# A change to a kernel

A Trainium2 kernel in Tile. Each change is traced through the code before it is run; then its result is given, and at the end why.

## The inputs

From the reference program:

~~~python
D_MODEL = 1024
BATCH = 1
SEQ = 512
DEPTH = 2
N_A_LAYERS = DEPTH // 2
N_B_LAYERS = DEPTH - N_A_LAYERS
HEAD_DIM = 64
MIX_WIDTH = D_MODEL
MEM_HEADS = 4
MEM_WIDTH = MEM_HEADS * HEAD_DIM
N_MEM = 256
LRU_WIDTH = MIX_WIDTH - MEM_WIDTH
LRU_BLOCKS = 6
LRU_BLOCK = LRU_WIDTH // LRU_BLOCKS
CONV_WIDTH = 4
LRU_C = 8.0
SWA_Q_HEADS = (MIX_WIDTH - MEM_WIDTH) // HEAD_DIM
SWA_KV_HEADS = 4
SWA_GROUP = SWA_Q_HEADS // SWA_KV_HEADS
KV_WIDTH = SWA_KV_HEADS * HEAD_DIM
WINDOW = 128
BLOCK = 128
ROPE_DIM = HEAD_DIM // 4
ROPE_THETA = 500000.0
D_FF = -(-8 * D_MODEL // (3 * 256)) * 256
A_IN_WIDTH = 2 * LRU_WIDTH + MEM_WIDTH
B_IN_WIDTH = SWA_Q_HEADS * HEAD_DIM + MEM_WIDTH
EPS = 1e-6
NEG_INF = -1e30
DEPTH_2 = 1
GRID_W = 64
CTX_LEN = 256
D_MIX = D_MODEL
D_MLSTM = D_MIX // 2
MLSTM_HEADS = 4
MLSTM_DH = D_MLSTM // MLSTM_HEADS
QKV_BLOCK = 4
N_QKV_BLOCKS = D_MLSTM // QKV_BLOCK
CONV_K = 3
CHUNK = 128
D_FOURIER = D_MIX - D_MLSTM
FOURIER_GROUPS = 4
N_EXPERT_GROUPS = 4
def setup_inputs(seed=0):
    out = dict(first_inputs(seed))
    for name, value in second_inputs(seed + 1).items():
        if name != "x":
            out[name + "_2"] = value
    return out
def setup_inputs(seed=0):
    import zlib
    import numpy as np
    out = dict(_drawn_inputs(seed))
    spreads = {}
    factors = {'b_gate_r': 4.741,
     'b_gate_i': 3.34,
     'sinks': 3.397,
     'ctx_2': 2.859,
     'b_ada_2': 3.359,
     'g_pre_mix_2': 3.141,
     'g_post_mix_2': 3.848,
     'g_post_ffn_2': 8.0,
     'conv_b_2': 4.97,
     'mlstm_norm_w_2': 7.524,
     'mlstm_skip_2': 8.0,
     'b_router_group_2': 4.276,
     'b_router_expert_2': 8.0}
    for name, (base, spread) in spreads.items():
        noise = np.random.default_rng([zlib.crc32(name.encode()), seed]).standard_normal(out[name].shape)
        drawn = base * np.exp(spread * noise) if base else spread * noise
        out[name] = jnp.asarray(drawn.astype(out[name].dtype))
    for name, factor in factors.items():
        out[name] = (out[name] * factor).astype(out[name].dtype)
    return out
~~~

## The kernel

This version passes the check below. Parts that the changes do not touch are left out, as marked.

~~~python
import math
import numpy as np
import concourse.bass as bass
import concourse.tile as tile
from concourse import mybir
F32 = mybir.dt.float32
F32R = mybir.dt.float32r
I32 = mybir.dt.int32
AF = mybir.ActivationFunctionType
ALU = mybir.AluOpType
AX = mybir.AxisListType
PSUM = bass.MemoryType.PSUM
DRAM = bass.MemoryType.DRAM
P = 128
T = 512
D = 1024
NM = 256
DFF = 2816
EPS = 1e-6
NEG = -1e30
FFN_PARTS = [(0, 8), (8, 7), (15, 7)]
HEAD_ORDER = [0, 3, 1, 4, 2, 5, 6, 9, 7, 10, 8, 11]
Q_PERM = np.concatenate([np.arange(h * 64, h * 64 + 64) for h in HEAD_ORDER])
def _cols(v):
    return np.ascontiguousarray(v.reshape(-1, P).T)
def _feat(x):
    n = x.shape[0]
    return np.ascontiguousarray(x.T.reshape(-1, P, n).transpose(1, 0, 2))
def _wchunks(w, width=256):
    k, m = w.shape
    return np.ascontiguousarray(w.reshape(k // P, P, m // width, width).transpose(2, 1, 0, 3))
VEC = {}
CST = {}
CS1 = {}
CS2 = {}
NE = 16
ORDER_F = [0, 1, 2, 3, 4, 5]
ORDER_B = [1, 0, 5, 4, 3, 2]
def _pack(parts, table):
    at = 0
    out = []
    for name, a in parts:
        table[name] = (at, a.shape[1])
        at += a.shape[1]
        out.append(a)
    return np.ascontiguousarray(np.concatenate(out, 1))
def _consts():
# ... lines 48 to 52 left out
    C = np.ones((P, T), f)
    S = np.zeros((P, T), f)
# ... lines 55 to 77 left out
    def blk(x):
        return x.reshape(4, P, T).transpose(1, 0, 2).reshape(P, 4 * T).astype(f)
# ... lines 80 to 92 left out
def _consts3():
    f = np.float32
    m = np.arange(P)
    lt = (m[:, None] < m[None, :]).astype(f)
    io = np.broadcast_to(np.arange(4, dtype=f), (P, 4))
    eb = np.broadcast_to((np.arange(NE) * T).astype(f), (P, NE))
    return np.ascontiguousarray(np.concatenate([lt, io, eb], 1))
def _sincos():
    f = np.float32
    q = D // 4
    freq = (f(1.0) / (f(10000.0) ** (np.arange(q, dtype=f) / f(q)))).astype(f)
    rows, cols = T // 64, 64
    r = np.arange(rows, dtype=f)[:, None] * freq
    c = np.arange(cols, dtype=f)[:, None] * freq
    er = np.concatenate([np.sin(r), np.cos(r)], -1)
    ec = np.concatenate([np.sin(c), np.cos(c)], -1)
    emb = np.concatenate([np.broadcast_to(er[:, None], (rows, cols, D // 2)),
                          np.broadcast_to(ec[None], (rows, cols, D // 2))], -1)
    return emb.reshape(T, D).astype(f)
def _bdiag(w):
    out = np.zeros((4, P, P), w.dtype)
    w = w.reshape(4, 32, 4, 4)
    for b in range(32):
        out[:, 4 * b:4 * b + 4, 4 * b:4 * b + 4] = w[:, b]
    return np.ascontiguousarray(out.transpose(1, 0, 2))
def prep(i):
# ... lines 119 to 188 left out
    a["b_rt"] = np.ascontiguousarray(np.concatenate([i["b_router_group_2"][0], i["b_router_expert_2"][0]])[None])
    g = i["w_gate_2"][0].reshape(NE, 8, P, T)
    u = i["w_up_2"][0].reshape(NE, 8, P, T)
    a["w_gu"] = np.ascontiguousarray(np.concatenate([g, u], 3).transpose(0, 2, 1, 3))
    a["w_dn"] = np.ascontiguousarray(i["w_down_2"][0].reshape(NE, 4, P, D).transpose(0, 2, 1, 3))
    tab = D + np.arange(NE * T, dtype=np.int32)
    a["tab0"] = np.ascontiguousarray(tab.reshape(NE * T, 1))
    a["dest"] = np.ascontiguousarray(
        (np.arange(T, dtype=np.int32).reshape(4, P).T[:, :, None] * 2 + np.arange(2, dtype=np.int32)).reshape(P, 8))
    return a
class Kern:
    def __init__(self, tc, I, O, tap=None):
        self.tc, self.nc, self.I, self.O = tc, tc.nc, I, O
        self.tapf = tap
        self.fake = None
    def tap(self, name, ap):
        if self.tapf and name in self.O:
            self.nc.sync.dma_start(self.O[name], ap)
    def v(self, name):
        s, n = VEC[name]
        return self.vec[:, s:s + n]
    def c(self, name):
        if name in CST:
            s, n = CST[name]
            return self.cst[:, s:s + n]
        s, n = CS1[name]
        return self.cst1[:, s:s + n]
    def X1(self, shape, dt=F32):
        return self.px.tile([P, *shape], dt, name="X1")
    def split(self, hi, lo, src, scale=None):
        nc = self.nc
        if scale is None:
            nc.scalar.copy(hi, src)
            nc.vector.tensor_sub(lo, src, hi.bitcast(F32))
        else:
            nc.scalar.activation(hi, src, AF.Copy, scale=scale)
            nc.vector.scalar_tensor_tensor(lo, src, scale, hi.bitcast(F32), op0=ALU.mult, op1=ALU.subtract)
    def mm3(self, ps, wh, wl, xh, xl, start, stop):
        mm = self.nc.tensor.matmul
        mm(ps, lhsT=wh, rhs=xh, start=start, stop=False)
        mm(ps, lhsT=wh, rhs=xl, start=False, stop=False)
        mm(ps, lhsT=wl, rhs=xh, start=False, stop=stop)
    def wload(self, src, K, gain=None):
        nc = self.nc
        raw = self.pw.tile([P, K, 256], F32, name="wraw", bufs=self.rawb)
        nc.sync.dma_start(raw, src)
        out = []
        for k0 in range(0, K, 4):
            n = min(4, K - k0)
            hi = self.pw.tile([P, 4, 256], F32R, name="whi", bufs=self.wbufs)
            lo = self.pw.tile([P, 4, 256], F32R, name="wlo", bufs=self.wbufs)
            if gain is None:
                self.split(hi[:, :n], lo[:, :n], raw[:, k0:k0 + n])
            else:
                for k in range(n):
                    self.split(hi[:, k], lo[:, k], raw[:, k0 + k], gain[:, k0 + k:k0 + k + 1])
            out.append((hi, lo))
        return out
    def dense(self, chunks, K, xh, xl, N, evac, first=4, gain=None, order=None):
        M = len(chunks) * 2
# ... lines 249 to 252 left out
        while i < M:
# ... lines 254 to 257 left out
            for m in grp:
                if m // 2 not in loaded:
                    loaded[m // 2] = self.wload(chunks[m // 2], K, gain)
                ps.append(self.pps.tile([P, T], F32, name="mm", bufs=6))
            for k in range(K):
                for m, p in zip(grp, ps):
                    hi, lo = loaded[m // 2][k // 4]
                    o = (m % 2) * P
                    self.mm3(p[:, :N], hi[:, k % 4, o:o + P], lo[:, k % 4, o:o + P], xh[:, k, :N], xl[:, k, :N],
                             k == 0, k == K - 1)
            for m, p in zip(grp, ps):
                evac(m, p[:, :N])
    def rsqrt(self, y, x, w):
        nc = self.nc
        t = self.pt.tile([P, w], I32, name="rs_t", bufs=2)
        a = self.pt.tile([P, w], F32, name="rs_a", bufs=2)
        nc.vector.tensor_scalar(t, x.bitcast(I32), 1, None, op0=ALU.logical_shift_right)
        nc.vector.tensor_scalar(y.bitcast(I32), t, -1.0, 1597463007.0, op0=ALU.mult, op1=ALU.add)
        for _ in range(3):
            nc.vector.tensor_mul(a, y, y)
            nc.vector.scalar_tensor_tensor(a, a, -0.5, x, op0=ALU.mult, op1=ALU.mult)
            nc.vector.scalar_tensor_tensor(y, a, 1.5, y, op0=ALU.add, op1=ALU.mult)
    def rstd_row(self, accs, N, out, dim=D):
        nc = self.nc
        nt = N // P
        ps = self.pps.tile([P, T], F32, name="ax", bufs=2)
# ... lines 284 to 287 left out
        x = self.pt.tile([P, 4], F32, name="rs_x", bufs=2)
        y = self.pt.tile([P, 4], F32, name="rs_y", bufs=2)
        nc.vector.tensor_scalar(x[:, :nt], ps[:, :nt], 1.0 / dim, EPS, op0=ALU.mult, op1=ALU.add)
        self.rsqrt(y[:, :nt], x[:, :nt], nt)
        dg = self.pt.tile([P, 4, P], F32, name="tmp", bufs=self.tb)
        nc.vector.tensor_mul(dg[:, :nt], self.c("ident")[:, None, :].to_broadcast([P, nt, P]),
                             y[:, :nt, None].to_broadcast([P, nt, P]))
        ps2 = self.pps.tile([P, T], F32, name="ax", bufs=2)
        nc.tensor.matmul(ps2[:, :N], lhsT=self.ones, rhs=dg[:, :nt].rearrange("p a b -> p (a b)"), start=True, stop=True)
        nc.scalar.copy(out, ps2[:, :N])
    def tmp(self, n=T):
        t = self.pt.tile([P, T], F32, name="tmp", bufs=self.tb)
        return t[:, :n]
    def sq_acc(self, acc, src, first):
        nc = self.nc
        if first:
            nc.scalar.activation(acc, src, AF.Square)
        else:
            s = self.tmp(acc.shape[-1])
            nc.scalar.activation(s, src, AF.Square)
            nc.gpsimd.tensor_add(acc, acc, s)
    def acc_tile(self, n=T):
        t = self.pt.tile([P, T], F32, name="acc", bufs=2)
        return t[:, :n]
    def row_tile(self, n=T):
        t = self.pt.tile([P, T], F32, name="rrow", bufs=2)
        return t[:, :n]
    def post_norm(self, mix, acc, gain, h, next_gain, last=None):
# ... lines 316 to 319 left out
        if last is None:
            xh = self.p1.tile([P, 8, T], F32R, name="xh")
            xl = self.p1.tile([P, 8, T], F32R, name="xl")
        acc2 = self.acc_tile() if last is None else last
        for c in range(8):
            t = self.tmp()
            nc.vector.scalar_tensor_tensor(t, mix[:, c], gain[:, c:c + 1], rr, op0=ALU.mult, op1=ALU.mult)
            (nc.gpsimd if c % 2 else nc.vector).tensor_add(h[:, c], h[:, c], t)
            if last is None:
                self.split(xh[:, c], xl[:, c], h[:, c], None if next_gain is None else next_gain[:, c:c + 1])
            self.sq_acc(acc2, h[:, c], c == 0)
        if last is not None:
            return acc2
        rr2 = self.row_tile()
        self.rstd_row([acc2], T, rr2)
        return xh, xl, rr2
    def out_proj(self, chunks, yh, yl):
        mix = self.X1([8, T])
        acc = self.acc_tile()
        def evac(m, ps):
            self.sq_acc(acc, ps, m == 0)
            self.nc.vector.tensor_copy(mix[:, m], ps)
        self.dense(chunks, 8, yh, yl, T, evac)
        return mix, acc
    def ffn(self, l, xh, xl, rr):
# ... lines 345 to 348 left out
        for p, (s, n) in enumerate(FFN_PARTS):
            ah = self.p1.tile([P, 8, T], F32R, name="ah")
            al = self.p1.tile([P, 8, T], F32R, name="al")
            gt = {}
            def evac(m, ps):
                j = m // 2
                t = self.tmp()
                if m % 2 == 0:
                    nc.vector.tensor_mul(t, ps, rr)
                    nc.scalar.activation(t, t, AF.Silu)
                    gt[j] = t
                else:
                    nc.vector.tensor_mul(t, ps, rr)
                    (nc.gpsimd if j % 2 else nc.vector).tensor_mul(t, t, gt.pop(j))
                    self.split(ah[:, j], al[:, j], t)
# ... lines 364 to 368 left out
            def evac2(m, ps):
                if p == 0:
                    nc.vector.tensor_copy(mix[:, m], ps)
                else:
                    nc.vector.tensor_add(mix[:, m], mix[:, m], ps)
                if last:
                    self.sq_acc(acc, mix[:, m], m == 0)
            self.dense([self.I[f"w_fo{l}_{p}"][j] for j in range(4)], n, ah, al, T, evac2, first=2)
        return mix, acc
    def mem_kv(self):
# ... lines 379 to 381 left out
        mh = self.p1.tile([P, 8, NM], F32R, name="ah")
        ml = self.p1.tile([P, 8, NM], F32R, name="al")
# ... lines 384 to 390 left out
        for l in range(2):
            mk = self.p1.tile([P, 2, NM], F32, name=f"mk{l}")
            mv = self.p1.tile([P, 2, 256], F32, name=f"mv{l}")
            self.mk.append(mk)
            self.mv.append(mv)
            def evac(m, ps):
                if m < 2:
                    nc.vector.tensor_mul(mk[:, m], ps, rr)
                    return
                t = self.tmp(NM)
                nc.vector.tensor_mul(t, ps, rr)
                pt = self.pps.tile([P, T], F32, name="ax", bufs=2)
                for b in range(2):
                    nc.tensor.transpose(pt[:, b * P:(b + 1) * P], t[:, b * P:(b + 1) * P], self.c("ident"))
                nc.scalar.copy(mv[:, :, (m - 2) * P:(m - 1) * P], pt[:, :256].rearrange("p (b f) -> p b f", b=2))
            self.dense([self.I[f"w_mem{l}"][j] for j in range(2)], 8, mh, ml, NM, evac)
    def pv_evac(self, pls, yh, yl, c):
        for r, ps in enumerate(pls):
            s = slice(64 * r, 64 * r + 64)
            self.nc.scalar.copy(yh[s, c], ps[s])
            self.nc.vector.tensor_sub(yl[s, c], ps[s], yh[s, c].bitcast(F32))
    def mem_attn(self, l, mq, yh, yl):
        nc = self.nc
        mk, mv = self.mk[l], self.mv[l]
        for c in range(2):
            pts = [self.p1.tile([P, 2, T], F32, name="pT", bufs=2) for _ in range(2)]
            for tp in range(2):
                pss = [self.pps.tile([P, 2, NM], F32, name="mm", bufs=6) for _ in range(2)]
# ... lines 419 to 423 left out
                for r in range(2):
                    ps = pss[r]
                    st = self.pt.tile([P, 3, 2], F32, name="at_s", bufs=3)
                    nc.vector.reduce_max(st[:, 0], ps, axis=AX.X)
                    nc.vector.tensor_scalar(st[:, 0], st[:, 0], -0.125, None, op0=ALU.mult)
                    e = self.pt.tile([P, 2, NM], F32, name="tmp", bufs=self.tb)
# ... lines 430 to 433 left out
                    px = self.pps.tile([P, 2, 2, P], F32, name="ax", bufs=2)
# ... lines 435 to 440 left out
            for r in range(2):
                ps = self.pps.tile([P, T], F32, name="mm", bufs=6)
# ... lines 443 to 446 left out
    def log_sigmoid_cols(self, out, x, n):
        nc = self.nc
        t = self.p1.tile([P, 4, n], F32, name="ls")
# ... lines 450 to 462 left out
    def layer_a(self, h):
        nc = self.nc
        I = self.I
        xh = self.p1.tile([P, 8, T], F32R, name="xh")
        xl = self.p1.tile([P, 8, T], F32R, name="xl")
# ... lines 468 to 474 left out
        kv = self.p1.tile([P, 4, T], F32, name="kv")
        wg = kv[:, :3].rearrange("p a (b c) -> p (a b) c", b=4).rearrange("p (a j) c -> p a j c", j=2)
        nc.sync.dma_start(wg, I["w_gate"])
        lam = self.p1.tile([P, 3, 6], F32, name="lam")
# ... lines 479 to 481 left out
        hb = self.p1.tile([P, 2, 6], F32, name="hb")
# ... lines 483 to 486 left out
        sc = self.p1.tile([P, 8, T], F32, name="ah")
        av, vv, zv = {}, {}, {}
        mq = hs[:, 6:8]
        def lru1(c):
# ... lines 491 to 498 left out
            pr = [self.pps.tile([P, T], F32, name="ax", bufs=2) for _ in range(2)]
# ... lines 500 to 513 left out
        def lru2(c):
            z, v, a = zv[c], vv[c], av[c]
            nc.scalar.activation(z, z, AF.Sqrt)
            nc.vector.memset(z[:, 0:1], 1.0)
            nc.vector.scalar_tensor_tensor(v, v, 0.5, z, op0=ALU.mult, op1=ALU.mult)
            nc.vector.tensor_tensor_scan(hs[:, c], a, v, 0.0, op0=ALU.mult, op1=ALU.add)
        xrs = {}
        st = {}
        def evac(m, ps):
# ... lines 523 to 530 left out
            elif m < 8:
                nc.vector.tensor_mul(mq[:, m - 6], ps, rr)
                if m == 7:
                    st["yh"] = self.p1.tile([P, 8, T], F32R, name="ah")
                    st["yl"] = self.p1.tile([P, 8, T], F32R, name="al")
# ... lines 536 to 552 left out
    def rope(self, out, src):
        nc = self.nc
        ps = self.pps.tile([P, T], F32, name="ax", bufs=2)
        nc.tensor.matmul(ps, lhsT=self.c("perm"), rhs=src, start=True, stop=True)
        t = self.tmp()
        nc.vector.tensor_mul(t, ps, self.c("ropes"))
        nc.gpsimd.tensor_mul(out, src, self.c("ropec"))
        nc.gpsimd.tensor_add(out, out, t)
    def layer_b(self, h, xh, xl, rr, acc2):
        nc = self.nc
        I = self.I
        kv = self.p1.tile([P, 4, T], F32, name="kv")
        kT = kv[:, :2]
        vt = kv[:, 2:].rearrange("p a (b c) -> p (a b) c", b=2)
        sk = self.p1.tile([P, 12], F32, name="sk")
        nc.sync.dma_start(sk, I["sinks"].to_broadcast([P, 12]))
        def evac_kv(m, ps):
            t = self.tmp()
            nc.vector.tensor_mul(t, ps, rr)
            if m < 2:
                self.rope(kT[:, m], t)
                return
            pt = self.pps.tile([P, 4, P], F32, name="ax", bufs=2)
            for b in range(4):
                nc.tensor.transpose(pt[:, b], t[:, b * P:(b + 1) * P], self.c("ident"))
            nc.scalar.copy(vt[:, :, (m - 2) * P:(m - 1) * P], pt)
        self.dense([I["w_kv"][j] for j in range(2)], 8, xh, xl, T, evac_kv, gain=self.v("norm_kv"))
        qm = self.X1([8, T])
        yh = self.p1.tile([P, 8, T], F32R, name="ah")
        yl = self.p1.tile([P, 8, T], F32R, name="al")
        def swa(c):
            kc = c // 3
            pls = [self.pps.tile([P, T], F32, name="mm", bufs=6) for _ in range(2)]
            skc = sk[:, 2 * c:2 * c + 2]
            for np_ in range(2):
                pss = [self.pps.tile([P, 2, 256], F32, name="mm", bufs=6) for _ in range(2)]
# ... lines 589 to 595 left out
                for r in range(2):
                    ps = pss[r]
                    e = self.pt.tile([P, 2, 256], F32, name="tmp", bufs=self.tb)
                    st = self.pt.tile([P, 5, 2], F32, name="sw_s", bufs=3)
# ... lines 600 to 614 left out
                    px = self.pps.tile([P, 2, 2, P], F32, name="ax", bufs=2)
                    pT = self.pt.tile([P, 2, 2, P], F32, name="tmp", bufs=self.tb)
# ... lines 617 to 633 left out
        def evac_q(m, ps):
            if m >= 6:
                nc.vector.tensor_mul(qm[:, m], ps, rr)
                if m == 7:
                    self.mem_attn(1, qm[:, 6:8], yh, yl)
                return
            t = self.tmp()
            nc.vector.tensor_mul(t, ps, rr)
            self.rope(qm[:, m], t)
            swa(m)
# ... lines 644 to 649 left out
        for f in range(2):
            po = self.p1.tile([P, 4, T], F32, name="kv")
# ... lines 652 to 656 left out
    def c2(self, name):
        s, n = CS2[name]
        return self.cst2[:, s:s + n]
    def ada_start(self):
        nc = self.nc
        self.sc = self.pt.tile([P, 2, 8], F32, name="silc")
        for j, n in enumerate(("c", "c_ctx")):
            nc.scalar.activation(self.sc[:, j], self.v(n), AF.Silu)
        self.ada_next = 0
    def ada_step(self):
# ... lines 667 to 671 left out
        raw = self.pw.tile([P, 8, 256], F32, name="wraw", bufs=self.rawb)
        nc.sync.dma_start(raw, self.I["w_ada"][j])
        for w in range(2 if j < 8 else 1):
# ... lines 675 to 681 left out
            ps = self.pps.tile([P, T], F32, name="ax", bufs=2)
# ... lines 683 to 687 left out
            else:
                r, o = divmod((j - 8) * 256, D)
                ro = self.pt.tile([1, 3, 256], F32, name="rowt", bufs=1)
# ... lines 691 to 699 left out
    def conv3(self, out, x, n, st):
        nc = self.nc
        for c in range(4):
            y = self.tmp(n)
            nc.scalar.activation(y, x[:, c], AF.Identity, bias=self.v("conv_b_2")[:, c:c + 1],
                                 scale=self.v("conv2_w1")[:, c:c + 1])
            nc.vector.scalar_tensor_tensor(y[:, 1:], x[:, c, :n - 1], self.v("conv2_w0")[:, c:c + 1], y[:, 1:],
                                           op0=ALU.mult, op1=ALU.add)
            nc.vector.scalar_tensor_tensor(y[:, :n - 1], x[:, c, 1:], self.v("conv2_w2")[:, c:c + 1], y[:, :n - 1],
                                           op0=ALU.mult, op1=ALU.add)
            nc.scalar.activation(out[:, c], y, AF.Silu)
    def features(self, xm, act, n, q, k, v, G, c0):
        nc = self.nc
        for w, (src, dst) in enumerate(((act, q), (act, k), (xm, v))):
            for c in range(4):
                ps = self.pps.tile([P, T], F32, name="mm", bufs=6)
                nc.tensor.matmul(ps[:, :n], lhsT=self.wqkv[:, w, c], rhs=src[:, c], start=True, stop=True)
                nc.scalar.copy(dst[:, c], ps[:, :n])
        ps = self.pps.tile([P, T], F32, name="ax", bufs=2)
        for w, src in enumerate((q, k, v)):
# ... lines 720 to 726 left out
        for t in range(n // P):
            for src, dst in ((k, self.ktok), (v, self.vext)):
                px = self.pps.tile([P, 4, P], F32, name="mm", bufs=6)
# ... lines 730 to 732 left out
    def mix_in(self, h, acc):
        nc, tc, I = self.nc, self.tc, self.I
        gs = self.pm.tile([P, 2, 8], F32, name="gs")
        for w in range(2):
            nc.vector.scalar_tensor_tensor(gs[:, w], self.modc[:, w, 8:16], 1.0, self.v("g_pre_mix_2"),
                                           op0=ALU.add, op1=ALU.mult)
        def modulate(dh, dl, src, w, n, rr):
            for c in range(8):
                t = self.tmp(n)
                sh = self.modc[:, w, c:c + 1]
                nc.vector.scalar_tensor_tensor(t, src[:, c], gs[:, w, c:c + 1], rr, op0=ALU.mult, op1=ALU.mult)
                nc.scalar.activation(dh[:, c], t, AF.Identity, bias=sh)
                nc.vector.scalar_tensor_tensor(dl[:, c], t, sh, dh[:, c].bitcast(F32), op0=ALU.add, op1=ALU.subtract)
        with tc.tile_pool(name="pa", bufs=1) as pa, tc.tile_pool(name="pw2", bufs=1) as pw:
            self.pw = pw
            self.wqkv = pa.tile([P, 3, 4, P], F32, name="wqkv")
            nc.sync.dma_start(self.wqkv, I["w_qkv"])
            self.wif = pa.tile([P, 12, P], F32, name="wif")
            nc.sync.dma_start(self.wif, I["w_if"])
            wfo = self.pt.tile([P, 4, P], F32, name="tmp", bufs=self.tb)
            nc.sync.dma_start(wfo, I["w_four"])
            dftc = pa.tile([P, 2, P], F32, name="dftc")
            nc.sync.dma_start(dftc, I["dftc"])
            ab = pa.tile([P, 4, 2, P], F32, name="ab")
            for j in range(2):
                ps = self.pps.tile([P, 4, P], F32, name="mm", bufs=6)
                nc.tensor.matmul(ps, lhsT=dftc[:, j], rhs=wfo, start=True, stop=True)
                nc.scalar.copy(ab[:, :, j], ps)
            NC = 256
# ... lines 762 to 764 left out
            qkv = self.pm.tile([P, 3, 4, NC], F32, name="X2")
            c3 = self.pm.tile([P, 2, 8, NC], F32R, name="X3")
# ... lines 767 to 780 left out
            xl = self.pm.tile([P, 8, T], F32R, name="X2")
            modulate(xh, xl, h, 0, T, rr)
            xu = self.pm.tile([P, 2, 4, T], F32, name="X4")
            xm, u = xu[:, 0], xu[:, 1]
            def evac(m, ps):
                if m < 4:
                    nc.vector.tensor_copy(xm[:, m], ps)
                    if m == 3:
                        self.conv3(self.act, xm, T, None)
                elif m < 8:
                    nc.scalar.activation(self.sz[:, m - 4], ps, AF.Silu)
                else:
                    nc.vector.tensor_copy(u[:, m - 8], ps)
            self.dense([I["w_in2"][j] for j in range(6)], 8, xh, xl, T, evac)
            qk = self.pm.tile([P, 2, 4, T], F32, name="X2")
# ... lines 796 to 799 left out
            for t in range(4):
                for g in range(0, 4, 2):
                    ps = self.pps.tile([P, 2, 256], F32, name="mm", bufs=6)
# ... lines 803 to 806 left out
    def gate_rows(self, pb):
        nc = self.nc
        W = 768
        ig, f = self.G
        a01 = pb.tile([64, W], F32, name="gM")
        nc.sync.dma_start(a01, self.I["a01"][0:64])
        b = pb.tile([64, W], F32, name="gb")
        t = pb.tile([64, W], F32, name="gt")
        t1 = pb.tile([P, W], F32, name="gT1")
        t2 = pb.tile([P, W], F32, name="gT2")
        sm = pb.tile([64, 4, 6], F32, name="gsm")
# ... lines 818 to 824 left out
        M = pb.tile([64, W], F32, name="gM")
# ... lines 826 to 828 left out
        F, B = slice(0, 32), slice(32, 64)
# ... lines 830 to 853 left out
        dg = pb.tile([64, 8, 6], F32, name="gdg")
        nc.vector.tensor_mul(dg, self.c2("rowsel")[0:64, :, None].to_broadcast([64, 8, 6]),
                             dc[:, None, :].to_broadcast([64, 8, 6]))
        ps = self.pps.tile([P, T], F32, name="ax", bufs=2)
        nc.tensor.matmul(ps[:, :48], lhsT=self.ones[0:64], rhs=dg.rearrange("p a b -> p (a b)"), start=True, stop=True)
        self.decay = self.pk.tile([P, 8, 6], F32, name="decay")
        nc.vector.tensor_copy(self.decay, ps[:, :48].rearrange("p (a b) -> p a b", b=6))
        self.colt = self.pk.tile([P, 6, 2, P], F32, name="colt")
        for ch in range(6):
            px = self.pps.tile([P, 2, P], F32, name="ax", bufs=2)
# ... lines 864 to 866 left out
        self.mh = self.pk.tile([64, T], F32R, name="mh")
        self.ml = self.pk.tile([64, T], F32R, name="mlo")
# ... lines 869 to 871 left out
        self.selr = self.pk.tile([64, 8, P], F32R, name="selr")
        for j in range(2):
            ss = self.pt.tile([P, 4, P], F32, name="tmp", bufs=self.tb)
            nc.sync.dma_start(ss[0:64], self.I["sel"][0:64, 4 * j:4 * j + 4])
            nc.scalar.copy(self.selr[:, 4 * j:4 * j + 4], ss[0:64])
    def col(self, ch, kind, d, h):
        r = 64 * (kind % 2) + 32 * d + h
        return self.colt[:, ch, kind // 2, r:r + 1]
    def mlstm(self, pb):
        nc = self.nc
        scale = P ** -0.5
        for h in range(4):
            hout = pb.tile([P, 4, P], F32, name="hout", bufs=2)
            s_ps = self.pps.tile([P, 4, P], F32, name="mm", bufs=6)
# ... lines 886 to 888 left out
            s_sb = pb.tile([P, 4, P], F32, name="ssb", bufs=2)
            nc.scalar.activation(s_sb, s_ps, AF.Copy, scale=scale)
            for d in range(2):
                r = 4 * d + h
                order = (ORDER_F, ORDER_B)[d]
                kw = pb.tile([P, 5, P], F32, name="kw", bufs=2)
                C = pb.tile([P, 5, 132], F32, name="C", bufs=2)
                for j in range(5):
                    ch = order[j]
                    nc.vector.tensor_scalar(kw[:, j], self.ktok[:, ch, h], self.col(ch, 1, d, h), None, op0=ALU.mult)
                    cps = self.pps.tile([P, T], F32, name="mm", bufs=6)
# ... lines 900 to 906 left out
                mps = self.pps.tile([P, 4, P], F32, name="ax", bufs=2)
                nc.tensor.matmul(mps, lhsT=self.selr[:, r], rhs=self.mh, start=True, stop=False)
                nc.tensor.matmul(mps, lhsT=self.selr[:, r], rhs=self.ml, start=False, stop=True)
                dd = pb.tile([P, 4, P], F32, name="dd", bufs=2)
# ... lines 911 to 916 left out
                for ch in range(4):
                    pos = order.index(2 + ch) - 1
                    p1 = self.pps.tile([P, 2, 256], F32, name="mm", bufs=6)
# ... lines 920 to 922 left out
                    nm = pb.tile([P, 132], F32, name="nm", bufs=3)
# ... lines 924 to 935 left out
            mv = pb.tile([P, 4, 2], F32, name="lnmv", bufs=2)
            rs = pb.tile([P, 4], F32, name="lnr", bufs=2)
            for ch in range(4):
                bs = pb.tile([P, 6], F32, name="lnbs", bufs=2)
                nc.vector.bn_stats(bs, hout[:, ch])
                nc.vector.bn_aggr(mv[:, ch], bs)
            va = pb.tile([P, 4], F32, name="lnva", bufs=2)
            nc.vector.tensor_scalar(va, mv[:, :, 1], EPS, None, op0=ALU.add)
            self.rsqrt(rs, va, 4)
            hps = self.pps.tile([P, T], F32, name="ax", bufs=2)
# ... lines 946 to 954 left out
    def fourier(self):
        nc = self.nc
        ct = self.c2("ct").rearrange("p (a b) -> p a b", b=T)
        st = self.c2("st").rearrange("p (a b) -> p a b", b=T)
        for g in range(4):
            ps = self.pps.tile([P, T], F32, name="mm", bufs=6)
            for t in range(4):
                for j, m in enumerate((ct, st)):
                    nc.tensor.matmul(ps, lhsT=self.pq[:, t, g, j * P:(j + 1) * P], rhs=m[:, t], start=t + j == 0,
                                     stop=t + j == 4)
            self.split(self.yh[:, 4 + g], self.yl[:, 4 + g], ps)
    def row_bcast(self, out, r):
        self.nc.sync.dma_start(out, self.modr[r:r + 1].to_broadcast([P, D]))
    def cols_rstd(self, out, ssq, n=4):
        nc = self.nc
        x = self.pt.tile([P, 4], F32, name="rs_x", bufs=2)
        nc.vector.tensor_scalar(x, ssq, 1.0 / D, EPS, op0=ALU.mult, op1=ALU.add)
        self.rsqrt(out, x, 4)
    def mix_out(self, h):
        nc, tc, I = self.nc, self.tc, self.I
        with tc.tile_pool(name="pc", bufs=1) as pc:
            rows = pc.tile([P, 3, D], F32, name="rows")
# ... lines 977 to 979 left out
            for t in range(4):
                for f in range(2):
                    px = self.pps.tile([P, 4, P], F32, name="mm", bufs=6)
# ... lines 983 to 985 left out
            y = self.pm.tile([P, 4, D], F32, name="X2")
            ssq = pc.tile([P, 3, 4], F32, name="ssq")
            for f in range(2):
                ps = [self.pps.tile([P, T], F32, name="mm", bufs=6) for _ in range(4)]
                for kk in range(2):
                    raw = pc.tile([P, 4, T], F32, name="wraw2", bufs=2)
                    nc.sync.dma_start(raw, I["w_out2"][f, kk])
                    for k in range(4):
                        hi = pc.tile([P, T], F32R, name="whi2", bufs=6)
                        lo = pc.tile([P, T], F32R, name="wlo2", bufs=6)
                        self.split(hi, lo, raw[:, k])
                        kc = 4 * kk + k
                        for t in range(4):
                            s = slice(t * P, (t + 1) * P)
                            self.mm3(ps[t], self.yh[:, kc, s], self.yl[:, kc, s], hi, lo, kc == 0, kc == 7)
                for t in range(4):
                    nc.vector.tensor_copy(y[:, t, f * T:(f + 1) * T], ps[t])
# ... lines 1003 to 1005 left out
            rs = pc.tile([P, 2, 4], F32, name="rs")
# ... lines 1007 to 1013 left out
            hT = pc.tile([P, 8, T], F32, name="hT")
            for t in range(4):
# ... lines 1016 to 1019 left out
                for f in range(2):
                    px = self.pps.tile([P, 4, P], F32, name="mm", bufs=6)
                    for c in range(4):
                        o = (4 * f + c) * P
                        nc.tensor.transpose(px[:, c], y[:, t, o:o + P], self.c("ident"))
                    nc.scalar.copy(hT[:, 4 * f:4 * f + 4, t * P:(t + 1) * P], px)
            self.tap("h2", y)
            wr = pc.tile([P, 8, 20], F32, name="wr")
            nc.sync.dma_start(wr, I["w_rt"])
            br = pc.tile([P, 20], F32, name="br")
            nc.sync.dma_start(br, I["b_rt"].to_broadcast([P, 20]))
            lps = self.pps.tile([P, 4, 20], F32, name="ax", bufs=2)
# ... lines 1032 to 1034 left out
            lg = pc.tile([P, 4, 20], F32, name="lg")
            nc.vector.tensor_add(lg, lps, br[:, None].to_broadcast([P, 4, 20]))
            self.route(pc, lg)
    def route(self, pc, lg):
        nc = self.nc
        g, e = lg[:, :, 0:4], lg[:, :, 4:20].rearrange("p t (g j) -> p t g j", j=4)
        c3 = pc.tile([P, P + 20], F32, name="c3")
        nc.sync.dma_start(c3, self.I["cst3"])
        lt, io, eb = c3[:, :P], c3[:, P:P + 4], c3[:, P + 4:]
        dest = self.pm2.tile([P, 8], I32, name="dest")
# ... lines 1045 to 1047 left out
        def t4(*sh):
            n[0] += 1
            return pc.tile([P, *sh], F32, name=f"rt{n[0]}")
        def b4(x):
            return x[:, :, None].to_broadcast([P, 4, 4])
        def first_max(x):
            mx, oh, ix = t4(4), t4(4, 4), t4(4)
            nc.vector.reduce_max(mx, x, axis=AX.X)
            nc.vector.tensor_tensor(oh, x, b4(mx), op=ALU.is_equal)
            nc.vector.scalar_tensor_tensor(oh, oh, -100.0, io_b, op0=ALU.mult, op1=ALU.add)
            nc.vector.tensor_reduce(ix, oh, axis=AX.X, op=ALU.min)
            nc.vector.tensor_tensor(oh, oh, b4(ix), op=ALU.is_equal)
            return mx, oh
# ... lines 1061 to 1081 left out
        A = [t4(4, 16), t4(4, 16)]
# ... lines 1083 to 1087 left out
        AA = t4(4, 16)
        nc.vector.tensor_add(AA, A[0], A[1])
        rp = self.pps.tile([P, 5, 16], F32, name="ax", bufs=2)
        for t in range(4):
            for u in range(t):
                nc.tensor.matmul(rp[:, t], lhsT=self.ones, rhs=AA[:, u], start=u == 0, stop=False)
            nc.tensor.matmul(rp[:, t], lhsT=lt, rhs=AA[:, t], start=t == 0, stop=True)
        for t in range(4):
            nc.tensor.matmul(rp[:, 4], lhsT=self.ones, rhs=AA[:, t], start=t == 0, stop=t == 3)
# ... lines 1097 to 1099 left out
        pos, posi = t4(4, 2), self.pm2.tile([P, 4, 2], I32, name="posi")
# ... lines 1101 to 1114 left out
        ti = pc.tile([64, P], I32, name="ti")
        nc.sync.dma_start(ti, self.tab.rearrange("(r s) o -> r (s o)", s=P))
        tf = pc.tile([64, P], F32, name="tf")
        nc.vector.tensor_copy(tf, ti)
        tp = self.pps.tile([P, 64], F32, name="ax", bufs=2)
# ... lines 1120 to 1123 left out
    def moe(self, O):
        nc, tc, I = self.nc, self.tc, self.I
        with tc.tile_pool(name="pe", bufs=1) as pe:
            cnts = [nc.values_load(self.cnt[0:1, e:e + 1], min_val=0, max_val=T) for e in range(NE)]
            def gather(i):
                xg = pe.tile([P, D], F32, name="xg", bufs=2)
                nc.gpsimd.indirect_dma_start(out=xg, out_offset=None, in_=self.h2d[:],
                                             in_offset=bass.IndirectOffsetOnAxis(ap=self.srci[:, i:i + 1], axis=0))
                return xg
            def scatter(i, yo):
                nc.gpsimd.indirect_dma_start(out=self.yd[:],
                                             out_offset=bass.IndirectOffsetOnAxis(ap=self.dsti[:, i:i + 1], axis=0),
                                             in_=yo, in_offset=None)
            def transposed(src, n, split):
                out = []
                for f in range(n // 4):
                    px = self.pps.tile([P, 4, P], F32, name="ax", bufs=2)
                    for c in range(4):
                        o = (4 * f + c) * P
                        nc.tensor.transpose(px[:, c], src[:, o:o + P], self.c("ident"))
                    hi = pe.tile([P, 4, P], F32R if split else F32, name="tph" if split else "tpf", bufs=5 if split else 3)
                    if split:
                        lo = pe.tile([P, 4, P], F32R, name="tpl", bufs=5)
                        self.split(hi, lo, px)
                        out.append((hi, lo))
                    else:
                        nc.scalar.copy(hi, px)
                        out.append((hi, None))
                return out
            def block(i, xt, gu, dn, fast, between=None):
                ps = [self.pps.tile([P, T], F32, name="mm", bufs=6) for _ in range(2)]
                for k in range(8):
                    hi, lo = xt[k // 4]
                    w = gu(k)
                    for j in range(2):
                        s = slice(j * T, (j + 1) * T)
                        if fast:
                            self.mm3(ps[j], hi[:, k % 4], lo[:, k % 4], w[0][:, s], w[1][:, s], k == 0, k == 7)
                        else:
                            nc.tensor.matmul(ps[j], lhsT=hi[:, k % 4], rhs=w[:, s], start=k == 0, stop=k == 7)
                a = pe.tile([P, T], F32, name="a", bufs=2)
                nc.scalar.activation(a, ps[0], AF.Silu)
                nc.vector.tensor_mul(a, a, ps[1])
                if between:
                    between()
                (at,) = transposed(a, 4, fast)
                yo = pe.tile([P, D], F32, name="yo", bufs=2)
                ps = [self.pps.tile([P, T], F32, name="mm", bufs=6) for _ in range(2)]
                for k in range(4):
                    w = dn(k)
                    for j in range(2):
                        s = slice(j * T, (j + 1) * T)
                        if fast:
                            self.mm3(ps[j], at[0][:, k], at[1][:, k], w[0][:, s], w[1][:, s], k == 0, k == 3)
                        else:
                            nc.tensor.matmul(ps[j], lhsT=at[0][:, k], rhs=w[:, s], start=k == 0, stop=k == 3)
                nc.scalar.copy(yo[:, :T], ps[0])
                nc.vector.tensor_copy(yo[:, T:], ps[1])
                scatter(i, yo)
            raws, cache, xts = {}, {}, {}
            def loads(e):
                rg = pe.tile([P, 8, D], F32, name="rg", bufs=2)
                rd = pe.tile([P, 4, D], F32, name="rd", bufs=2)
                for k in range(0, 8, 2):
                    nc.sync.dma_start(rg[:, k:k + 2], I["w_gu"][e][:, k:k + 2])
                for k in range(0, 4, 2):
                    nc.sync.dma_start(rd[:, k:k + 2], I["w_dn"][e][:, k:k + 2])
                raws[e] = (rg, rd)
            def piece(e, which, k):
                if (e, which, k) not in cache:
                    hi = pe.tile([P, D], F32R, name="ehi", bufs=4)
                    lo = pe.tile([P, D], F32R, name="elo", bufs=4)
                    self.split(hi, lo, raws[e][which][:, k])
                    cache[e, which, k] = (hi, lo)
                return cache[e, which, k]
            def rest(e, b):
                with tc.If(cnts[e] > b * P):
                    rg, rd = raws[e]
                    xt = transposed(gather(4 * e + b), 8, False)
                    block(4 * e + b, xt, lambda k: rg[:, k], lambda k: rd[:, k], False)
                    if b < 3:
                        rest(e, b + 1)
            loads(0)
            xts[0] = transposed(gather(0), 8, True)
            for e in range(NE):
                nxt = e + 1 < NE
                if nxt:
                    loads(e + 1)
                    xg = gather(4 * (e + 1))
                def between():
                    if nxt:
                        xts[e + 1] = transposed(xg, 8, True)
                block(4 * e, xts[e], lambda k: piece(e, 0, k), lambda k: piece(e, 1, k), True, between)
                if nxt:
                    for k in range(2):
                        piece(e + 1, 0, k)
                rest(e, 1)
        with tc.tile_pool(name="pf", bufs=1) as pf:
            row = pf.tile([P, D], F32, name="row")
            self.row_bcast(row, 3)
            ssq = pf.tile([P, 4], F32, name="ssq")
            rs = pf.tile([P, 4], F32, name="rs")
            ys = []
            for t in range(4):
                yi = pf.tile([P, 2, D], F32, name="yi", bufs=4)
# ... lines 1229 to 1240 left out
    def second(self, h, acc):
        nc, tc, I = self.nc, self.tc, self.I
        with tc.tile_pool(name="pq", bufs=1) as pq:
            self.pq_ = pq
            self.G = [pq.tile([64, 768], F32, name=f"G{j}") for j in range(2)]
            self.ktok = pq.tile([P, 6, 4, P], F32, name="ktok")
            self.vext = pq.tile([P, 6, 4, 129], F32, name="vext")
            nc.vector.memset(self.vext[:, :, :, P:P + 1], 1.0)
            self.act = pq.tile([P, 4, T], F32, name="act")
            self.sz = pq.tile([P, 4, T], F32, name="sz")
# ... lines 1251 to 1257 left out
            self.yh = self.pm.tile([P, 8, T], F32R, name="X3")
            self.yl = self.pm.tile([P, 8, T], F32R, name="X4")
            n2 = sum(n for _, n in CS2.values())
            with tc.tile_pool(name="pk", bufs=1) as pk:
                self.pk = pk
                self.cst2 = pk.tile([P, n2], F32, name="cst2")
                nc.sync.dma_start(self.cst2, I["cst2"])
                with tc.tile_pool(name="pg", bufs=1) as pg:
                    self.gate_rows(pg)
                with tc.tile_pool(name="pb", bufs=1) as pb:
                    self.wis = pb.tile([P, 4, 8], F32, name="wis")
# ... lines 1269 to 1279 left out
    def run(self):
# ... lines 1281 to 1284 left out
        with tc.tile_pool(name="p0", bufs=1) as p0, tc.tile_pool(name="pm2", bufs=1) as pm2, \
                tc.tile_pool(name="px", bufs=1) as px, \
                tc.tile_pool(name="pd", bufs=1, space=DRAM) as pd, \
                tc.tile_pool(name="pps", bufs=1, space=PSUM) as pps:
# ... lines 1289 to 1291 left out
            self.vec = p0.tile([P, nv], F32, name="vec")
            nc.sync.dma_start(self.vec, self.I["vec"])
            self.ones = p0.tile([P, P], F32, name="ones")
            nc.vector.memset(self.ones, 1.0)
            self.cst = p0.tile([P, ncst], F32, name="cst")
            self.modc = p0.tile([P, 2, 16], F32, name="modc")
            acc2 = p0.tile([P, T], F32, name="acc2")
            self.wk = pm2.tile([P, 2, 4], F32, name="wk")
            self.cnt = pm2.tile([1, 16], I32, name="cnt")
            self.dsti = pm2.tile([P, 64], I32, name="dsti")
            self.srci = pm2.tile([P, 64], I32, name="srci")
            self.tab = pd.tile([NE * T, 1], I32, name="tab")
            self.h2d = pd.tile([T, D], F32, name="h2d")
            self.yd = pd.tile([D + NE * T, D], F32, name="yd")
            self.modr = pd.tile([4, D], F32, name="modr")
            with tc.tile_pool(name="ph", bufs=1) as ph:
                h = ph.tile([P, 8, T], F32, name="h")
                with tc.tile_pool(name="pt1", bufs=1) as pt, tc.tile_pool(name="p1", bufs=1) as p1, \
                        tc.tile_pool(name="pw", bufs=1) as pw:
                    self.pt, self.p1, self.pw = pt, p1, pw
                    if self.fake is None:
# ... lines 1313 to 1317 left out
                        self.cst1 = p1.tile([P, n1], F32, name="cst1")
# ... lines 1319 to 1323 left out
                        self.tap("hB2", h)
                    else:
                        nc.sync.dma_start(h, self.I["fake"])
                        nc.sync.dma_start(self.cst, self.I["cst"])
# ... lines 1328 to 1339 left out
                with tc.tile_pool(name="pt2", bufs=1) as pt, tc.tile_pool(name="pm", bufs=1) as pm:
                    self.pt, self.pm = pt, pm
                    self.second(h, acc)
            with tc.tile_pool(name="pt3", bufs=1) as pt:
                self.pt = pt
                self.moe(self.O["out"])
def kernel(**inputs):
    import concourse.bacc as bacc
    from concourse.bass_utils import run_bass_kernel_spmd
    arrays = prep({k: np.asarray(v) for k, v in inputs.items()})
    nc = bacc.Bacc("TRN2", target_bir_lowering=False, num_devices=1)
    I = {k: nc.dram_tensor(k + "_in", a.shape, mybir.dt.from_np(a.dtype), kind="ExternalInput").ap()
         for k, a in arrays.items()}
    out = nc.dram_tensor("out_0", (T, D), F32, kind="ExternalOutput").ap()
    with tile.TileContext(nc) as tc:
        Kern(tc, I, {"out": out}).run()
    r = run_bass_kernel_spmd(nc, [{k + "_in": a for k, a in arrays.items()}], core_ids=[0])
    return r.results[0]["out_0"].reshape(1, T, D)
~~~

## The check

Each version is built for the chip and then run in the instruction-level simulator with its race detector on. The run must end, and the outputs must be finite and agree with the reference within bounds. A version can fail by a data race, a semaphore race, a deadlock, NaN or inf, wrong values, a read of memory that it has not written, or a refusal by the build. The simulator fills memory that was never written with NaN and refuses most reads of bytes that still belong to an earlier tile. Tile gives a tile its slot at its first write; tiles of one tag take their slots in the order in which the code first writes them, while other ready work may be reordered; a deadlock over slots is found when the kernel is built.

## Change 1, to the kernel above

~~~diff
--- before.py
+++ after.py
@@ -218,8 +218,9 @@
     def split(self, hi, lo, src, scale=None):
         nc = self.nc
         if scale is None:
-            nc.scalar.copy(hi, src)
+            ins = nc.scalar.copy(hi, src)
             nc.vector.tensor_sub(lo, src, hi.bitcast(F32))
+            return ins
         else:
             nc.scalar.activation(hi, src, AF.Copy, scale=scale)
             nc.vector.scalar_tensor_tensor(lo, src, scale, hi.bitcast(F32), op0=ALU.mult, op1=ALU.subtract)
@@ -1167,7 +1168,7 @@
                 if between:
                     between()
                 (at,) = transposed(a, 4, fast)
-                yo = pe.tile([P, D], F32, name="yo", bufs=2)
+                yo = pe.tile([P, D], F32, name="yo", bufs=4)
                 ps = [self.pps.tile([P, T], F32, name="mm", bufs=6) for _ in range(2)]
                 for k in range(4):
                     w = dn(k)
@@ -1179,45 +1180,63 @@
                             nc.tensor.matmul(ps[j], lhsT=at[0][:, k], rhs=w[:, s], start=k == 0, stop=k == 3)
                 nc.scalar.copy(yo[:, :T], ps[0])
                 nc.vector.tensor_copy(yo[:, T:], ps[1])
-                scatter(i, yo)
+                return yo
             raws, cache, xts = {}, {}, {}
-            def loads(e):
-                rg = pe.tile([P, 8, D], F32, name="rg", bufs=2)
-                rd = pe.tile([P, 4, D], F32, name="rd", bufs=2)
-                for k in range(0, 8, 2):
-                    nc.sync.dma_start(rg[:, k:k + 2], I["w_gu"][e][:, k:k + 2])
-                for k in range(0, 4, 2):
-                    nc.sync.dma_start(rd[:, k:k + 2], I["w_dn"][e][:, k:k + 2])
-                raws[e] = (rg, rd)
-            def piece(e, which, k):
+            def load(e, j, after=None):
+                if j == 0:
+                    rg = pe.tile([P, 8, D], F32, name="rg", bufs=2)
+                    rd = pe.tile([P, 4, D], F32, name="rd", bufs=2)
+                    raws[e] = (rg, rd)
+                rg, rd = raws[e]
+                k = 2 * (j % 4)
+                if j < 4:
+                    i = nc.sync.dma_start(rg[:, k:k + 2], I["w_gu"][e][:, k:k + 2])
+                else:
+                    i = nc.sync.dma_start(rd[:, k:k + 2], I["w_dn"][e][:, k:k + 2])
+                if after is not None:
+                    tc.add_manual_dep(i.ins, after.ins.name,
+                                      mybir.DependencyInfo(mybir.DependencyClass.Sync, mybir.DependencyReason.DATA),
+                                      reason="pace")
+            def piece(e, which, k, ahead=False):
                 if (e, which, k) not in cache:
                     hi = pe.tile([P, D], F32R, name="ehi", bufs=4)
                     lo = pe.tile([P, D], F32R, name="elo", bufs=4)
-                    self.split(hi, lo, raws[e][which][:, k])
-                    cache[e, which, k] = (hi, lo)
-                return cache[e, which, k]
+                    ins = self.split(hi, lo, raws[e][which][:, k])
+                    cache[e, which, k] = (hi, lo, ins)
+                hi, lo, ins = cache[e, which, k]
+                n = 8 * which + k
+                if not ahead and e + 1 < NE:
+                    if n == 0:
+                        load(e + 1, 0)
+                    elif n in (4, 6, 8, 10, 11):
+                        load(e + 1, (4, 6, 8, 10, 11).index(n) + 1, ins)
+                return hi, lo
             def rest(e, b):
                 with tc.If(cnts[e] > b * P):
                     rg, rd = raws[e]
                     xt = transposed(gather(4 * e + b), 8, False)
-                    block(4 * e + b, xt, lambda k: rg[:, k], lambda k: rd[:, k], False)
+                    scatter(4 * e + b, block(4 * e + b, xt, lambda k: rg[:, k], lambda k: rd[:, k], False))
                     if b < 3:
                         rest(e, b + 1)
-            loads(0)
-            xts[0] = transposed(gather(0), 8, True)
+            xgs = {0: gather(0)}
+            for j in range(6):
+                load(0, j)
+            xts[0] = transposed(xgs[0], 8, True)
             for e in range(NE):
                 nxt = e + 1 < NE
                 if nxt:
-                    loads(e + 1)
-                    xg = gather(4 * (e + 1))
+                    xgs[e + 1] = gather(4 * (e + 1))
+                if e:
+                    scatter(4 * (e - 1), yo)
                 def between():
                     if nxt:
-                        xts[e + 1] = transposed(xg, 8, True)
-                block(4 * e, xts[e], lambda k: piece(e, 0, k), lambda k: piece(e, 1, k), True, between)
+                        xts[e + 1] = transposed(xgs[e + 1], 8, True)
+                yo = block(4 * e, xts[e], lambda k: piece(e, 0, k), lambda k: piece(e, 1, k), True, between)
                 if nxt:
                     for k in range(2):
-                        piece(e + 1, 0, k)
+                        piece(e + 1, 0, k, True)
                 rest(e, 1)
+            scatter(4 * (NE - 1), yo)
         with tc.tile_pool(name="pf", bufs=1) as pf:
             row = pf.tile([P, D], F32, name="row")
             self.row_bcast(row, 3)
~~~

### Trace

1. The hunks in order.
 - `split`: the unscaled branch keeps the result of `nc.scalar.copy` and returns it.
 - `block`: tag `yo` goes from 2 to 4 buffers of [P, 1024] F32. The block returns `yo` instead of scattering it.
 - `loads(e)` becomes `load(e, j, after)`, one of six DMAs into `rg`/`rd`, with an optional Sync edge to an ACT copy.
 - `piece` caches a triple, returns a pair, and issues loads of expert e+1 at n = 0, 4, 6, 8, 10, 11 unless `ahead`.
 - `rest` scatters the returned tile inside the If.
 - The main loop moves the gather of expert 0 ahead of the loads, keeps gathers in `xgs`, and delays each fast scatter by one trip, with a final scatter after the loop.

2. Space: do two more `yo` slots fit? In bytes per partition, pool `pe` holds rg 2×32768 = 65536, rd 2×16384 = 32768, yo 4×4096 = 16384, xg 8192, ehi 16384, elo 16384, tph 10240, tpl 10240, tpf 6144 and a 4096, which makes 186368. Pool `px` is still open with `X1`, 8×512×4 = 16384, giving 202752. `ones` 512, `modc` 128 and `acc2` 2048 give 205440. wk 32, cnt 64, dsti 256, srci 256, dest 32 and posi 32 give 206112. The Trainium skill's SBUF page leaves about 208 KiB after the descriptor scratch, so about 6,700 bytes remain. `vec`, `cst` and the small `pt3` tiles must fit there. The widths nv and ncst are in left-out lines. The fake path loads only `cst`, and the later code needs only `ident` from it, so 512 bytes is plausible; `vec` holds groups of 8 or so columns, and 6 KiB would be over 1500 columns. No overflow is shown, though the exact total cannot be formed.

3. Are all six chunks of each expert loaded before they are read? Expert 0: `for j in range(6): load(0, j)` precedes everything that reads `raws[0]`. For e = 0, `gu(0)` gives n = 0 and `load(1, 0)`, creating the pair and writing rg[:, 0:2]. n = 4 gives j = 1 (k = 2), n = 6 gives j = 2 (k = 4), and n = 8, the first `dn`, gives j = 3 (k = 6). n = 10 gives j = 4, `2 * (4 % 4)` = 0, so rd[:, 0:2]; n = 11 gives j = 5, rd[:, 2:4]. Each k is called once per fast block, so no chunk is repeated or missed. `rg` 0..7 and `rd` 0..3 are covered. For e = 7 the same happens for expert 8. For e = 15, `e + 1 < NE` is false and nothing is issued.

4. Could the cached pieces suppress a load? The ahead pass makes (e+1, 0, 0) and (e+1, 0, 1) with `ahead=True`, which skips loads. In the next block `gu(0)` hits the cache, but the load test sits outside the `if ... not in cache`, so load(e+2, 0) still issues. The ahead pieces read rg[:, 0:2] of e+1, written by load(e+1, 0) earlier in block e.

5. Does the slot rotation of `rg`/`rd` close a cycle with the pacing edges? rg[2] takes the slot of rg[0] at load(2, 0), emitted in block 1 at n = 0. The readers of rg[0] are block 0's pieces and rest(0, 1..3), all emitted before. rd[2] is first written at n = 10 of block 1, again after every reader of rd[0]. The pacing edge makes a load of e+1 wait on a copy of expert e, which needs a chunk of e loaded one trip earlier. On the SP queue, load(e+1, 1) waits for copy (e, 0, 4); that copy needs load(e, 2), issued earlier, and an `ehi` slot freed by matmuls of piece (e, 0, 0). Nothing there depends on load(e+1, 1). Every edge points backward in code order.

6. Does the edge have a valid producer? `ins` is used only for n in (4, 6, 8, 10, 11). Those pieces are never made ahead, so their copies are traced in the same block as the load, outside any If. `self.split(hi, lo, raws...)` has no scale, so it returns the copy rather than None. If the argument order meant the reverse edge, the copy would wait on a load of the next expert, whose slot is released by earlier work, so that too has no cycle evident. The attribute `.ins` and the `Sync` class name cannot be checked from the printed lines.

7. Does holding `yo` across rest(e) exhaust its four slots? Written order per expert is f(e), r1, r2, r3. During rest(e), f(e) is unscattered and occupies one slot; three remain for r1, r2 and r3, and each of those is scattered within its own If. f(e-1) was scattered before block 4e. f(e+1) needs one slot, and scatter(4e) is emitted before block 4(e+1). For e = 15 the last scatter follows rest(15, 1). No wait points forward.

8. Which tile does the late scatter send? At e = 1, `scatter(0, yo)` runs before `yo = block(4, ...)`, so it uses block 0's tile. At e = 15 it sends index 56 with f(14). After the loop, index 60 goes with f(15). Indices 0, 4, ..., 60 are each sent once. `block`'s own `yo` is local, and the `if e:` guard avoids an unset name.

9. Does the new order of scatters change `yd`? The rest scatters of expert e now precede its fast scatter. `tab0` gives distinct rows D + arange(8192) to unclaimed slots, so the blocks were built to target separate rows; the route scatter is partly left out. All the scatters name `self.yd[:]`, so Tile sees them as conflicting and orders them. The final scatter lies inside `pe` before `pf`, whose reading lines are left out but come later in code order, hence behind the tracked write.

10. Gathers: xg(0) is written before the weights, which touch other tags. At trip e, xg(e+1) is written before block e and read in `between`; rest gathers come after, in the same order as before. Two slots suffice: xg(e) was consumed in the previous trip. The `tph`/`tpl` order, two for xts[e], one `at` and two for xts[e+1], totals 5. The between call comes before `at`, and none of those counts changed.

11. PSUM and the engine neighbours: `mm` and `ax` requests are unchanged. The scatter is now farther from the ACT and DVE writes of `yo`, and its read of both halves is still a tracked read after write on one tile. The gather ahead of it on the Pool queue reads `h2d` and writes `xg`, with no shared bytes. The removed `loads` block carried no explicit waits; the slot-release waits attach to the new first writes.

12. Weighing. The riskiest new access is the fast `yo` living across conditional blocks; it closes because four slots cover f, r1, r2, r3 and `scatter(4 * (e - 1), yo)` precedes the next block. The other residual risks are the SBUF total, whose `vec` and `cst` widths are unseen, and the spelling of the manual edge. No printed line shows a fault, so a pass is forecast.

Verdict before the run: it passes the check (chance of passing: 80 in 100).

### Result

The version passed the check.

## Why change 1 passed

A near version deadlocked:

~~~text
DeadlockException: Deadlock detected!
Tile ehi_11887 (needed by I-11889, InstTensorCopy from kernel.py::221) is waiting for a slot of tag 'ehi' (without tag= or offset=, a tile's tag is its name) of pool 'pe' (bufs=4); all of that tag's slots are held by ehi_11644, ehi_11648, ehi_11867, ehi_11877.
Tile xg_11653 (needed by I-11652, BassTileConditionalBlock from kernel.py::1200) is waiting for a slot of tag 'xg' (without tag= or offset=, a tile's tag is its name) of pool 'pe' (bufs=3); only 1 of that tag's slots is held (by xg_11472), but this control-flow block can't start until as many are free as its body uses.
[cut]
~~~

From that version to this one (the hunks that bear on the fault; one other is left out):

~~~diff
--- before.py
+++ after.py
@@ -1127,5 +1128,5 @@
             cnts = [nc.values_load(self.cnt[0:1, e:e + 1], min_val=0, max_val=T) for e in range(NE)]
             def gather(i):
-                xg = pe.tile([P, D], F32, name="xg", bufs=3)
+                xg = pe.tile([P, D], F32, name="xg", bufs=2)
                 nc.gpsimd.indirect_dma_start(out=xg, out_offset=None, in_=self.h2d[:],
                                              in_offset=bass.IndirectOffsetOnAxis(ap=self.srci[:, i:i + 1], axis=0))
@@ -1168,5 +1169,5 @@
                     between()
                 (at,) = transposed(a, 4, fast)
-                yo = pe.tile([P, D], F32, name="yo", bufs=2)
+                yo = pe.tile([P, D], F32, name="yo", bufs=4)
                 ps = [self.pps.tile([P, T], F32, name="mm", bufs=6) for _ in range(2)]
                 for k in range(4):
@@ -1180,45 +1181,61 @@
                 nc.scalar.copy(yo[:, :T], ps[0])
                 nc.vector.tensor_copy(yo[:, T:], ps[1])
-                scatter(i, yo)
+                return yo
             raws, cache, xts = {}, {}, {}
-            def loads(e):
-                rg = pe.tile([P, 8, D], F32, name="rg", bufs=2)
-                rd = pe.tile([P, 4, D], F32, name="rd", bufs=2)
-                for k in range(0, 8, 2):
-                    nc.sync.dma_start(rg[:, k:k + 2], I["w_gu"][e][:, k:k + 2])
-                for k in range(0, 4, 2):
-                    nc.sync.dma_start(rd[:, k:k + 2], I["w_dn"][e][:, k:k + 2])
-                raws[e] = (rg, rd)
-            def piece(e, which, k):
+            def load(e, j, after=None):
+                if j == 0:
+                    rg = pe.tile([P, 8, D], F32, name="rg", bufs=2)
+                    rd = pe.tile([P, 4, D], F32, name="rd", bufs=2)
+                    raws[e] = (rg, rd)
+                rg, rd = raws[e]
+                k = 2 * (j % 4)
+                if j < 4:
+                    i = nc.sync.dma_start(rg[:, k:k + 2], I["w_gu"][e][:, k:k + 2])
+                else:
+                    i = nc.sync.dma_start(rd[:, k:k + 2], I["w_dn"][e][:, k:k + 2])
+                if after is not None:
+                    tc.add_manual_dep(i.ins, after.ins.name,
+                                      mybir.DependencyInfo(mybir.DependencyClass.Sync, mybir.DependencyReason.DATA),
+                                      reason="pace")
+            def piece(e, which, k, ahead=False):
                 if (e, which, k) not in cache:
                     hi = pe.tile([P, D], F32R, name="ehi", bufs=4)
                     lo = pe.tile([P, D], F32R, name="elo", bufs=4)
-                    self.split(hi, lo, raws[e][which][:, k])
-                    cache[e, which, k] = (hi, lo)
-                return cache[e, which, k]
+                    ins = self.split(hi, lo, raws[e][which][:, k])
+                    cache[e, which, k] = (hi, lo, ins)
+                hi, lo, ins = cache[e, which, k]
+                n = 8 * which + k
+                if not ahead and e + 1 < NE:
+                    if n == 0:
+                        load(e + 1, 0)
+                    elif n in (4, 6, 8, 10, 11):
+                        load(e + 1, (4, 6, 8, 10, 11).index(n) + 1, ins)
+                return hi, lo
             def rest(e, b):
                 with tc.If(cnts[e] > b * P):
                     rg, rd = raws[e]
                     xt = transposed(gather(4 * e + b), 8, False)
-                    block(4 * e + b, xt, lambda k: rg[:, k], lambda k: rd[:, k], False)
+                    scatter(4 * e + b, block(4 * e + b, xt, lambda k: rg[:, k], lambda k: rd[:, k], False))
                     if b < 3:
                         rest(e, b + 1)
-            xgs = {0: gather(0), 1: gather(4)}
-            loads(0)
+            xgs = {0: gather(0)}
+            for j in range(6):
+                load(0, j)
             xts[0] = transposed(xgs[0], 8, True)
             for e in range(NE):
                 nxt = e + 1 < NE
-                if e + 2 < NE:
-                    xgs[e + 2] = gather(4 * (e + 2))
                 if nxt:
-                    loads(e + 1)
+                    xgs[e + 1] = gather(4 * (e + 1))
+                if e:
+                    scatter(4 * (e - 1), yo)
                 def between():
                     if nxt:
                         xts[e + 1] = transposed(xgs[e + 1], 8, True)
-                block(4 * e, xts[e], lambda k: piece(e, 0, k), lambda k: piece(e, 1, k), True, between)
+                yo = block(4 * e, xts[e], lambda k: piece(e, 0, k), lambda k: piece(e, 1, k), True, between)
                 if nxt:
                     for k in range(2):
-                        piece(e + 1, 0, k)
+                        piece(e + 1, 0, k, True)
                 rest(e, 1)
+            scatter(4 * (NE - 1), yo)
         with tc.tile_pool(name="pf", bufs=1) as pf:
             row = pf.tile([P, D], F32, name="row")
~~~

The riskiest point is holding tiles across `with tc.If(cnts[e] > b * P):`. The message states the deciding rule: a control-flow block "can't start until as many are free as its body uses".

In the near version, `xgs[e + 2] = gather(4 * (e + 2))` runs before block e, but that tile is read only by `between` in block e+1, after `rest(e, 1)`. Of three slots, one is held by xg_11472 and the block needing xg_11653 will not start with two free. The nested body gathers for b = 1, 2 and 3, so it likely wants all three. xg_11472 is likely that early gather. Its transposes take `ax` tiles first written after those of the If, so neither can go first. The ehi_11887 wait is likely secondary: pieces of the next block fill four slots whose matmuls need `mm` tiles behind the same If.

Here `xgs[e + 1] = gather(4 * (e + 1))` is read by `between` inside block e, before `rest(e, 1)`, so no `xg` tile is held across the If. The body's three gathers pass with two slots, so the demand is likely capped at `bufs`. Of the tags from which the If body takes new slots, the one tile now held across the If is the unscattered `yo`: `bufs=4` leaves three slots for blocks 1 to 3.

On a chip. No chip run of this version is shown, and a pass in the simulator leaves that open.

The trace in hindsight. Step 7 decided it: "three remain for r1, r2 and r3", which is also what the If must find free. It argued from scatter order and did not state that the slots must be free before the block starts. Step 10 has the `xg` order right ("read in `between`; rest gathers come after") but does not see that as the critical condition.

Step 2 is false in one phrase: "The fake path loads only `cst`"; the printed branch also loads `h`, and lines after it are left out. Its 206112 recounts correctly, but the fit of `vec` and `cst` was a guess. Step 9 rests on left-out lines in `route` and on Tile tracking `yd`.

The result settles the doubts on space and on the manual edge's spelling.

To carry over. When a gather or scatter moves across a Tile If, count for each tag from which the If body takes new slots the slots still held when the If starts, since as many as the body takes (likely capped at `bufs`) must be free before it begins; a tile of such a tag whose reader comes after the If can deadlock it.
